# A change to a kernel

A Trainium2 kernel in Tile. Each change is traced through the code before it is run; then its result is given, and at the end why.

## The inputs

From the reference program:

~~~python
D_MODEL = 1024
BATCH = 1
SEQ = 256
DEPTH = 2
N_HEADS = 8
N_KV_HEADS = 2
HEAD_DIM = 64
ATTN_WIDTH = N_HEADS * HEAD_DIM
KV_WIDTH = N_KV_HEADS * HEAD_DIM
WINDOW = 128
ROT_DIM = HEAD_DIM // 4
ROPE_THETA = 500000.0
HGRN_HEADS = 4
HGRN_HEAD_DIM = 128
HGRN_WIDTH = HGRN_HEADS * HGRN_HEAD_DIM
CHUNK = 64
NORM_EPS = 1e-6
MASK_VALUE = -1e30
SPLITS = (ATTN_WIDTH, KV_WIDTH, KV_WIDTH, ATTN_WIDTH,
          HGRN_WIDTH, HGRN_WIDTH, HGRN_WIDTH, HGRN_WIDTH,
          D_MODEL, D_MODEL)
IN_WIDTH = 2 * ATTN_WIDTH + 2 * KV_WIDTH + 4 * HGRN_WIDTH + 2 * D_MODEL
DEPTH_2 = 1
N_ATT_HEADS = 8
ATT_WIDTH = N_ATT_HEADS * HEAD_DIM
Q_BLOCK = 128
CONV_WIDTH = 512
CONV_K = 3
N_GROUPS = 4
EXPERTS_PER_GROUP = 4
N_EXPERTS = N_GROUPS * EXPERTS_PER_GROUP
TOP_K_IN_GROUP = 2
D_EXPERT = 256
PLE_DIM = 256
EPS = 1e-6
NEG_INF = -1e30
PROJ_SIZES = (ATT_WIDTH, ATT_WIDTH, ATT_WIDTH, N_ATT_HEADS,
              CONV_WIDTH, CONV_WIDTH, CONV_WIDTH, D_MODEL, D_MODEL)
def setup_inputs(seed=0):
    out = dict(first_inputs(seed))
    for name, value in second_inputs(seed + 1).items():
        if name != "x":
            out[name + "_2"] = value
    return out
def setup_inputs(seed=0):
    import zlib
    import numpy as np
    out = dict(_drawn_inputs(seed))
    spreads = {}
    factors = {'attn_sinks': 8.0,
     'lb_logits': 6.515,
     'q_norm_g_2': 3.968,
     'k_norm_g_2': 4.785,
     'b_rg_2': 3.176,
     'b_re_2': 21.435,
     'ple_norm_g_2': 6.364}
    for name, (base, spread) in spreads.items():
        noise = np.random.default_rng([zlib.crc32(name.encode()), seed]).standard_normal(out[name].shape)
        drawn = base * np.exp(spread * noise) if base else spread * noise
        out[name] = __import__('jax').numpy.asarray(drawn.astype(out[name].dtype))
    for name, factor in factors.items():
        out[name] = (out[name] * factor).astype(out[name].dtype)
    return out
~~~

## The kernel

This version passes the check below. Parts that the changes do not touch are left out, as marked.

~~~python
from contextlib import ExitStack, contextmanager
from collections import deque
import numpy as np
import concourse.bass as bass
import concourse.tile as tile
from concourse import mybir
F32 = mybir.dt.float32
F32R = mybir.dt.float32r
I32 = mybir.dt.int32
AF = mybir.ActivationFunctionType
OP = mybir.AluOpType
AX = mybir.AxisListType
PSUM = bass.MemoryType.PSUM
SEQ = 256
DM = 1024
KT = DM // 128
EPS = 1e-6
NEG = -1e30
LEVELS = (1, 2, 4, 8, 16, 32)
NL = len(LEVELS)
NG, EG = 4, 4
NE = NG * EG
NP = NE // 2
CAP = 64
ENGINES = (mybir.EngineType.PE, mybir.EngineType.DVE, mybir.EngineType.Activation, mybir.EngineType.Pool, mybir.EngineType.SP)
# ... lines 26 to 28 left out
    cols, at = [], {}
    def put(name, arr):
        arr = np.asarray(arr, np.float32).reshape(128, -1)
        at[name] = (sum(c.shape[1] for c in cols), arr.shape[1])
        cols.append(arr)
# ... lines 34 to 49 left out
    def __init__(self):
        self.parts, self.units, self.off = [], [], 0
    def add(self, tag, arr):
        arr = np.ascontiguousarray(arr).reshape(128, -1)
        self.units.append((tag, self.off, arr.shape[1]))
        self.parts.append(arr.reshape(-1))
        self.off += arr.size
    def rows(self, tag, m):
        k, n = m.shape
        per = min(2048 // n, k // 128)
        m = m.reshape(k // (128 * per), per, 128, n).transpose(0, 2, 1, 3)
        for u in m:
            self.add(tag, u)
    def cols(self, tag, m):
        k, n = m.shape
        w = 1024 // (k // 128)
        m = m.reshape(k // 128, 128, n // (2 * w), 2, w).transpose(2, 1, 3, 0, 4)
        for u in m:
            self.add(tag, u)
# ... lines 69 to 116 left out
def ahead(g, n):
    tc = g.tc
    tc.cur_priority -= n
    g.off += n
    yield
    g.off -= n
    tc.cur_priority += n
def build(tc, h, units, at, n_keep, out):
    nc = tc.nc
    es = ExitStack()
    with es:
        g = Ctx()
        g.nc, g.tc, g.h, g.at = nc, tc, h, at
        g.off = 0
        g.wp = es.enter_context(tc.tile_pool(name="weights", bufs=1))
        g.keep = es.enter_context(tc.tile_pool(name="keep", bufs=1))
        g.acc = es.enter_context(tc.tile_pool(name="acc", bufs=4, space=PSUM))
        g.sm = es.enter_context(tc.tile_pool(name="sm", bufs=4, space=PSUM))
        g.units = units
        g.mid = es.enter_context(tc.tile_pool(name="mid", bufs=1))
        g.nt4 = 27
        start(g, n_keep)
        with tc.tile_pool(name="first", bufs=1) as pool:
            g.p = pool
            last = second_mix(g, *first_block(g))
        with tc.tile_pool(name="moe", bufs=1, reuse_waits="tile") as pool:
            g.p = pool
            ple_out(g, out, moe(g, last))
def bcast(ap, n=128):
    return bass.AP(tensor=ap.tensor, offset=ap.offset, ap=[[0, n]] + [list(x) for x in ap.ap])
class Stream:
    RAW = 3
# ... lines 149 to 155 left out
        self.bufs, self.slack = 9, 0
        self.behind = ()
# ... lines 158 to 166 left out
    def give(self, *kinds):
        g = self.g
        self.room.extend(kinds)
        while self.room and (self.order or self.early):
# ... lines 171 to 179 left out
            else:
                if kind == "t8":
                    t = t8(g, "wx8", F32, (128, 2048))
                else:
                    t = g.wp.tile([128, 2080], F32, tag="raw", name="raw", bufs=3)
# ... lines 185 to 189 left out
    def queue(self, out, src):
        with self.g.tc.issue_after(self.issued.ins) if self.issued is not None else ExitStack():
            self.issued = self.g.nc.sync.dma_start(out=out, in_=src)
    def plain(self, tag, n):
        i = self.used
        assert self.g.units[i][0] == tag
        self.used += 1
        return [x.rearrange("p (k c) -> p k c", c=n) for x in self.pieces.pop(i)]
    def refill(self):
        done = [i for i in sorted(self.kinds) if i < self.used]
        self.give(*(k for k in map(self.kinds.pop, done) if k != "t8"))
        if self.loaded >= self.plain1:
# ... lines 202 to 208 left out
            if self.behind:
                self.prepare(2 * self.plain1 + min(self.spare["t4"], 2 * self.spare["raw"], self.cap))
    def after(self, *ins):
        self.behind = [i.ins for i in ins]
    def load(self, upto):
        g = self.g
        while self.loaded < min(upto, len(g.units) if self.used > self.plain0 else self.plain0):
            tag, off, w = g.units[self.loaded]
            t = g.wp.tile([128, 2080], F32, tag="raw", name="raw", bufs=3)
# ... lines 218 to 226 left out
    def prepare(self, upto):
        g = self.g
        while self.split < min(upto, self.limit, self.low + self.bufs):
# ... lines 230 to 236 left out
            with ahead(g, -10), ExitStack() as es:
                for ins in self.behind:
                    es.enter_context(g.tc.issue_after(ins))
                a = g.nc.scalar.copy(hi[:, :w], raw)
                b = g.nc.vector.tensor_sub(lo[:, :w], raw, hi[:, :w].bitcast(F32))
# ... lines 242 to 246 left out
    def pump(self):
        if self.split < self.low + self.bufs - self.slack:
            self.prepare(self.split + 1)
    def take(self, tag, n):
        i = self.taken
        assert self.g.units[i // 2][0] == tag, (tag, self.g.units[i // 2])
        self.taken += 1
        self.prepare(i + 1)
        hi, lo, w = self.half[i]
        v = lambda t: t[:, :w].rearrange("p (k c) -> p k c", c=n)
        return i, v(hi), v(lo)
    def free(self, i):
        self.done.add(i)
        del self.half[i]
        while self.low in self.done:
            self.low += 1
WAIT = object()
class Lazy:
    def __init__(self, make):
        self.make, self.tile = make, None
    def __call__(self):
        if self.tile is None:
            self.tile = self.make()
        return self.tile
class Act:
    def __init__(self, hi, lo, have=()):
        self.hi, self.lo, self.have = hi, lo, set(have)
class Filler:
    def __init__(self, g):
        self.g = g
        self.q = deque()
    def add(self, gen):
        self.q.append(gen)
        return gen
    def fill(self, n):
        with ahead(self.g, -self.g.off):
            return self.fill_now(n)
    def fill_now(self, n):
        done = 0
        while done < n and self.q:
            try:
                if next(self.q[0]) is WAIT:
                    break
                done += 1
                self.g.st.pump()
            except StopIteration:
                self.q.popleft()
        return done
    def until(self, gen):
        while gen in self.q:
            before = len(self.q)
            assert self.fill(1) or len(self.q) < before
    def all(self):
        self.fill(1 << 30)
        assert not self.q
def mm3(g, out, wl, wr, first, last):
    nc = g.nc
    (ah, al), (bh, bl) = wl, wr
    nc.tensor.matmul(out, ah, bh, start=first, stop=False)
    nc.tensor.matmul(out, ah, bl, start=False, stop=False)
    nc.tensor.matmul(out, al, bh, start=False, stop=last)
def rows_job(g, specs, act, n, nk=KT, per=None, tile_first=False):
# ... lines 309 to 311 left out
    def part(t, ps, j, hi, lo):
        s = slice(t * 128, (t + 1) * 128)
        for k in range(per):
            kk = j * per + k
            mm3(g, ps[:, :n], (hT[:, kk, s], lT[:, kk, s]), (hi[:, k], lo[:, k]), kk == 0, kk == nk - 1)
    if tile_first:
        held = {}
        for t in range(2):
            for tag, evac in specs:
                ps = g.acc.tile([128, 512], F32, tag="acc", name="acc")
                for j in range(nh):
                    while t not in act.have:
                        yield WAIT
                    if t == 0:
# ... lines 326 to 330 left out
                    if j == nh - 1:
                        with ahead(g, -10):
                            evac(t, ps)
                    yield
    else:
        for tag, evac in specs:
            while len(act.have) < 2:
                yield WAIT
            ps = [g.acc.tile([128, 512], F32, tag="acc", name="acc") for _ in range(2)]
            for jj in range(0, nh, 2):
                held = {}
                for t in range(2):
                    for j in range(jj, min(jj + 2, nh)):
# ... lines 344 to 349 left out
                        if j == nh - 1:
                            with ahead(g, -10):
                                evac(t, ps[t])
                        yield
def cols_job(g, tag, act, ncol, evac, nk=KT):
# ... lines 355 to 359 left out
    for c in range(ncol // 128):
        if c % 2 == 0:
            ps = g.acc.tile([128, 2, 256], F32, tag="acc", name="acc")
# ... lines 363 to 373 left out
        if c % 2:
            with ahead(g, -10):
                evac(c // 2, ps)
        yield
def start(g, n_keep):
# ... lines 379 to 381 left out
    g.x = [g.keep.tile([128, DM], F32, name=f"x{t}") for t in range(2)]
    g.const = g.keep.tile([128, n_keep], F32, name="const")
# ... lines 384 to 386 left out
    def c(name, n=0):
        o, k = g.at[name]
        return g.const[:, o:o + (n or k)]
    g.c = c
    g.half = g.keep.tile([128, 8], F32, name="half")
# ... lines 392 to 395 left out
def warm_up(g, n):
    ps = g.sm.tile([128, 512], F32, tag="s", name="warm")
    for i in range(n):
        g.nc.tensor.matmul(ps[:, 0:256], g.zero[:, 0:128], g.zero, start=True, stop=True)
def rsqrt_mean(g, out, ss, n, scale=1.0, eps=EPS):
    nc = g.nc
    nc.vector.tensor_scalar(out, ss, scale / n, eps * scale, op0=OP.mult, op1=OP.add)
    nc.gpsimd.tensor_tensor(out, out, g.half[:, :out.shape[-1]], op=OP.pow)
class MeanRoot:
    def __init__(self, g, x, scr, scale=1.0):
        self.g, self.x, self.scr, self.scale = g, x, scr, scale
        self.ss = g.p.tile([128, 2], F32, tag="ss", name="ss", bufs=2)
    def half(self, c):
        s = slice(c * 512, (c + 1) * 512)
        self.g.nc.scalar.activation(self.scr[:, s], self.x[:, s], AF.Square, accum_out=self.ss[:, c:c + 1])
    def end(self):
        g, ss = self.g, self.ss
        r = g.p.tile([128, 1], F32, tag="rs", name="rs", bufs=2)
        g.nc.vector.tensor_add(r, ss[:, 0:1], ss[:, 1:2])
        rsqrt_mean(g, r, r, DM, self.scale)
        return r
def norm_scale(g, x, wb, h, r, behind=None):
    nc = g.nc
    with g.tc.issue_after(behind.ins) if behind is not None else ExitStack():
        for c in range(2):
            s = slice(c * 512, (c + 1) * 512)
            nc.vector.scalar_tensor_tensor(h[:, s], x[:, s], r, wb[:, s], op0=OP.mult, op1=OP.mult)
def double_norm(g, x, wf, wb):
    nc = g.nc
    y, h = t4(g, "y", shape=(128, DM)), t4(g, "h", shape=(128, DM))
    m = MeanRoot(g, x, h)
    ss = g.p.tile([128, 2], F32, tag="ss2", name="ss2")
# ... lines 428 to 433 left out
    q = g.p.tile([128, 1], F32, tag="rs2", name="rs2")
    nc.vector.tensor_add(q, ss[:, 0:1], ss[:, 1:2])
    for _ in range(2):
# ... lines 437 to 439 left out
    for c in range(2):
        s = slice(c * 512, (c + 1) * 512)
        nc.vector.scalar_tensor_tensor(h[:, s], y[:, s], q, wb[:, s], op0=OP.mult, op1=OP.mult)
        nc.scalar.activation(x[:, s], y[:, s], AF.Copy, scale=r)
    return h
def split_to(g, hi, lo, src):
    return g.nc.scalar.copy(hi, src), g.nc.vector.tensor_sub(lo, src, hi.bitcast(F32))
def transpose_split(g, src, dst, t, b0, nb):
    nc = g.nc
    s = slice(t * 128, (t + 1) * 128)
    for b in range(b0, nb, 4):
        ps = g.sm.tile([128, 4, 128], F32, tag="s", name="tr")
        for k in range(4):
            nc.tensor.transpose(ps[:, k], src[:, (b + k) * 128:(b + k + 1) * 128], g.c("ident"))
        last = split_to(g, dst.hi[:, b:b + 4, s], dst.lo[:, b:b + 4, s], ps)
    if nb == dst.hi.shape[1]:
        dst.have.add(t)
    return last
def normed(g, wb, hT, before):
    fl = g.fl
    h = [None] * 2
    mr = [None] * 2
    def squares(t):
        h[t] = t4(g, "h", shape=(128, DM))
        mr[t] = MeanRoot(g, g.x[t], h[t])
        for c in range(2):
            mr[t].half(c)
    def rest(t, fill, behind=None):
        norm_scale(g, g.x[t], wb, h[t], mr[t].end(), behind)
        for b in (0, 4):
            if fill:
                fl.fill((4 if b else 6) if t else 3)
            last = transpose_split(g, h[t], hT, t, b, b + 4)
        return last
    if before is None:
        for t in range(2):
            squares(t)
# ... lines 477 to 488 left out
def load_row(g, tag, src, n=DM):
    t = g.p.tile([128, n], F32, tag=tag, name=tag, bufs=g.nwb if tag == "wb" else 1)
    g.nc.sync.dma_start(out=t, in_=bcast(src))
    return t
def first_setup(g):
    nc, h, p = g.nc, g.h, g.p
    n = g.at["ident"][1]
    nc.sync.dma_start(out=g.const[:, n:], in_=h["const"][:, n:g.const.shape[1]])
    o1 = g.at["masks"][0]
    e1 = o1 + g.at["masks"][1]
    g.masks = p.tile([128, NL, 128], F32, name="masks")
    nc.sync.dma_start(out=g.masks, in_=h["const"][:, o1:e1].rearrange("p (l t) -> p l t", t=128))
    g.hw = [load_row(g, f"hw{l}", h["hgrn_norm_w"][l], 128) for l in range(2)]
    g.sinks = [load_row(g, f"sinks{l}", h["attn_sinks"][l], 8) for l in range(2)]
def rope_tables(g):
    nc, h, k = g.nc, g.h, g.p
    pos = k.tile([128, 2], I32, name="pos")
    nc.sync.dma_start(out=pos, in_=h["positions"][0].rearrange("(t p) -> p t", p=128))
    freq = k.tile([128, 8], F32, name="freq")
# ... lines 508 to 510 left out
    posf = k.tile([128, 2], F32, name="posf")
    nc.vector.tensor_copy(posf, pos)
    ang = k.tile([128, 2, 2, 8], F32, name="ang")
    n = k.tile([128, 2, 8], F32, name="turns")
# ... lines 515 to 520 left out
    for c in (6.28125, 0.0019350051879882812, None):
        c = float(np.float32(rest)) if c is None else c
        nc.vector.scalar_tensor_tensor(si, n, -c, si, op0=OP.mult, op1=OP.add)
        rest -= c
# ... lines 525 to 531 left out
def t2(g, name, dt=F32, shape=(128, 512)):
    return g.p.tile(list(shape), dt, tag="t2", name=name, bufs=g.nt2)
def t4(g, name, dt=F32, shape=(128, 4, 256)):
    return g.mid.tile(list(shape), dt, tag="t4", name=name, bufs=g.nt4)
class Pair:
    def __init__(self, g, name, dt=F32):
        self.lazy = Lazy(lambda: t4(g, name, dt, (128, 2, 512)))
    def __getitem__(self, t):
        return self.lazy()[:, t]
def t8(g, name, dt=F32, shape=(128, 8, 256)):
    return g.mid.tile(list(shape), dt, tag="t8", name=name, bufs=4)
def silu2(g, out, x, scr):
    g.nc.scalar.activation(scr, x, AF.Tanh, scale=0.5)
    g.nc.vector.scalar_tensor_tensor(out, scr, 1.0, x, op0=OP.add, op1=OP.mult)
def first_block(g):
    nc, h, p, fl = g.nc, g.h, g.p, g.fl
    g.nt2, g.nwb = 4, 2
    wb = load_row(g, "wb", h["norm_w"][0])
    nc.sync.dma_start(out=g.x[1], in_=h["x"][0, 128:256, :])
    last = None
    for l in range(2):
        last = first_layer(g, l, wb, last)
        wb = load_row(g, "wb", h["norm_w"][1] if l == 0 else h["final_norm_w"])
    return last, wb
def lower_bound(g):
    nc, h, p = g.nc, g.h, g.p
    e = t2(g, "lbe", shape=(128, 4, 128))[0:4, 0:2]
    m = g.lbr = p.tile([4, 128], F32, name="lbr")
# ... lines 560 to 569 left out
def spread_bound(g):
    nc = g.nc
    both = Pair(g, "lb")
    ps = g.sm.tile([128, 4, 128], F32, tag="s", name="lbp")
    for a in range(4):
        nc.tensor.matmul(ps[:, a], g.c("ident")[0:4, a:a + 1].to_broadcast([4, 128]), g.lbr, start=True, stop=True)
    ps = ps.rearrange("p a d -> p (a d)")
    nc.scalar.copy(both[0], ps)
    nc.vector.tensor_scalar(both[1], ps, -1.0, 1.0, op0=OP.mult, op1=OP.add)
    return both[0], both[1]
def first_layer(g, l, wb, last):
# ... lines 581 to 586 left out
    def evac_f(t, ps):
        nc.scalar.activation(sg[t], ps, AF.Sigmoid)
        nc.scalar.activation(kin[t], ps, AF.Sigmoid, scale=-1.0)
        if l:
            nc.vector.tensor_mul(sg[t], sg[t], oml)
            nc.vector.tensor_add(sg[t], sg[t], lb)
            nc.vector.tensor_mul(kin[t], kin[t], oml)
    def evac_qh(c, ps):
        s = qh()[:, 2 * c:2 * c + 2]
        silu2(g, s, ps, s)
    def evac_i(t, ps):
        nc.scalar.copy(v[t], ps)
    qk, va = {}, {}
    def evac_q(t, ps):
        qk[t] = p.tile([128, 10, 64], F32, tag="qk", name="qk", bufs=2)
        o = qk[t][:, 0:8, :].rearrange("p (j g) d -> p g j d", g=2)
        nc.scalar.activation(o, ps.rearrange("p (g j d) -> p g j d", g=2, d=64), AF.Copy, scale=0.125)
    def evac_kv(t, ps):
        va[t] = p.tile([128, 128], F32, tag="va", name="va", bufs=2)
        nc.scalar.copy(qk[t][:, 8:10, :], ps[:, 0:128].rearrange("p (g d) -> p g d", g=2))
        nc.scalar.copy(va[t], ps[:, 128:256])
    def evac_g(t, ps):
        silu2(g, gs[t], ps, gs[t])
        nc.vector.scalar_tensor_tensor(
            gs[t].rearrange("p (a d) -> p a d", d=128), gs[t].rearrange("p (a d) -> p a d", d=128), 0.5,
            g.hw[l].unsqueeze(1).to_broadcast([128, 4, 128]), op0=OP.mult, op1=OP.mult)
    zT = Lazy(lambda: t4(g, "zT"))
    def evac_z(c, ps):
        s = zT()[:, 2 * c:2 * c + 2]
        silu2(g, s, ps, s)
    gate = {w: [Pair(g, "gate") for _ in range(2)] for w in "ab"}
    def evac_gate(which):
        def f(c, ps):
            s = gate[which][c // 2][c % 2].rearrange("p (c t) -> p c t", c=2)
            nc.scalar.activation(s, ps, AF.Tanh, scale=0.5)
        return f
    if l:
        jf = fl.add(rows_job(g, [("f", evac_f), ("i", evac_i)], hT, 512, tile_first=True))
    else:
        jf = fl.add(rows_job(g, [("f", evac_f), ("i", evac_i)], hT, 512))
    jqh = fl.add(cols_job(g, "qh", hT, 512, evac_qh))
# ... lines 628 to 634 left out
    fl.add(cols_job(g, "ga", hT, 1024, evac_gate("a")))
    end = normed(g, wb, hT, last)
    if l == 0:
        with g.tc.issue_after(end[0].ins), g.tc.issue_after(end[1].ins):
            rope_tables(g)
    fl.until(jf)
# ... lines 641 to 643 left out
    g.st.bufs, g.st.slack = 6, 1
    bT.hi, bT.lo = t4(g, "bTh", F32R), t4(g, "bTl", F32R)
    fl.until(jqh)
    with ahead(g, 20):
        hgrn(g, l, sg, kin, qh(), v, gs, bT, jg)
    fl.until(jkv)
    aT = attention(g, l, qk, va, zT, jz)
    g.st.bufs, g.st.slack = 8, 0
# ... lines 652 to 654 left out
def gate_of(gate, which, c):
    return gate[which][c // 2][c % 2].rearrange("p (c t) -> p c t", c=2)
def evac_b(g, gate):
    def f(c, ps):
        s = gate_of(gate, "b", c)
        g.nc.vector.scalar_tensor_tensor(s, s, 1.0, ps, op0=OP.add, op1=OP.mult)
    return f
def merge(g, aT, gate):
    nc, fl = g.nc, g.fl
    g.mT = Act(t8(g, "mTh", F32R), t8(g, "mTl", F32R))
    def evac_a(c, ps):
        s, m = gate_of(gate, "a", c), gate_of(gate, "b", c)
        nc.vector.scalar_tensor_tensor(s, s, 1.0, ps, op0=OP.add, op1=OP.mult)
        nc.vector.tensor_add(m, m, s)
        hi, lo = (x[:, 2 * c:2 * c + 2] for x in (g.mT.hi, g.mT.lo))
        nc.scalar.activation(hi, m, AF.Copy, scale=0.5)
        nc.vector.scalar_tensor_tensor(lo, m, 0.5, hi.bitcast(F32), op0=OP.mult, op1=OP.subtract)
    fl.add(cols_job(g, "upa", aT, 1024, evac_a, nk=4))
    fl.all()
def out_job(g, tag, order, held):
    nc = g.nc
    hT, lT = g.mT.hi, g.mT.lo
    for c, ts in order:
        ps = {t: g.acc.tile([128, 512], F32, tag="acc", name="acc") for t in ts}
        for j in range(4):
            for t in ts:
                if (c, j) not in held:
                    held[c, j] = [g.st.take(tag, 512), 0]
                i, hi, lo = held[c, j][0]
# ... lines 684 to 690 left out
                if j == 3:
                    c2 = slice(c * 512, (c + 1) * 512)
                    nc.vector.tensor_add(g.x[t][:, c2], g.x[t][:, c2], ps[t])
                yield
def project_out(g, tag, mixed=False):
    held = {}
    g.st.bufs, g.st.slack = 9, 0
    g.fl.all()
    if mixed:
        first, last = [(0, (0, 1)), (1, (0,))], [(1, (1,))]
    else:
        first, last = [(0, (0,)), (1, (0,))], [(0, (1,)), (1, (1,))]
    g.fl.add(out_job(g, tag, first, held))
    g.fl.all()
    return g.fl.add(out_job(g, tag, last, held))
def hgrn(g, l, f, kin, qh, v, gs, bT, jg):
    nc, p, fl = g.nc, g.p, g.fl
    FK, QA = t8(g, "FK"), t8(g, "QA")
    F, K, Q = FK[:, 0:4], FK[:, 4:8], QA[:, 0:4]
    A = QA[:, 4:8].rearrange("p j (t k) -> p (j t) k", t=2)
    for src, dst, name in ((f, F, "fTp"), (kin, K, "kTp")):
        for t in range(2):
            ps = g.sm.tile([128, 4, 128], F32, tag="s", name=name)
# ... lines 714 to 718 left out
    for t in range(2):
        ts = slice(t * 128, (t + 1) * 128)
        ps = g.sm.tile([128, 4, 128], F32, tag="s", name="sc")
# ... lines 722 to 724 left out
    halves = lambda ap, w: ap.rearrange("p a (n s b) -> p a n s b", s=2, b=w)
    cut = lambda ap: ap[:, :, :, 0] if ap.shape[-1] == 1 else ap
    T = F
    t_all, at = t2(g, "T"), 0
    T2 = t2(g, "T2", shape=(128, 4, 128))
    for i, w in enumerate(LEVELS):
        ps = g.sm.tile([128, 8, 64], F32, tag="s", name="sc")
# ... lines 732 to 739 left out
        for x, s in ((k1, 1), (q2, 0)):
            d = tv[:, :, :, s]
            nc.vector.tensor_mul(x, x, d if w == 1 else d.unsqueeze(3).to_broadcast([128, 4, n, w]))
        if w == 1:
            new = T2
        else:
            new = t_all[:, at:at + 4 * n].rearrange("p (a n) -> p a n", a=4)
            at += 4 * n
        nc.vector.tensor_mul(new, tv[:, :, :, 0], tv[:, :, :, 1])
        T = new
        m = cut(halves(g.masks[:, i].unsqueeze(1), w)[:, :, :, 1]).bitcast(I32)
        out = cut(halves(A, w)[:, :, :, 1])
        data = ps if w == 1 else ps.rearrange("p a (n b) -> p a n b", b=w)
        nc.vector.copy_predicated(out, m.to_broadcast(list(out.shape)), data)
        fl.fill(2)
    ps = g.sm.tile([128, 8, 64], F32, tag="s", name="sc")
# ... lines 756 to 762 left out
    ps = g.sm.tile([128, 4, 128], F32, tag="s", name="kdp")
# ... lines 764 to 769 left out
    ps = g.sm.tile([128, 4, 128], F32, tag="s", name="U")
    for a in range(4):
        nc.tensor.matmul(ps[:, a], kd[:, a], vt[0][:, a], start=True, stop=True)
    S = t2(g, "S", shape=(128, 4, 128))
    nc.scalar.copy(S, ps)
    pso = []
    for t in range(2):
        ps = g.sm.tile([128, 4, 128], F32, tag="s", name="o")
# ... lines 778 to 785 left out
    for t in range(2):
        o = t2(g, "o", shape=(128, 4, 128))
        nc.scalar.activation(o, pso[t], AF.Square)
        r = p.tile([128, 4], F32, tag="or", name="or", bufs=2)
# ... lines 790 to 796 left out
def attention(g, l, qk, va, zT, jz):
    nc, p, fl = g.nc, g.p, g.fl
    qT = t4(g, "qT")
    kT = p.tile([128, 256], F32, tag="kTa", name="kTa")
    psk = g.sm.tile([128, 256], F32, tag="s", name="kTp")
    for t in range(2):
# ... lines 803 to 812 left out
        ps = g.sm.tile([128, 4, 128], F32, tag="s", name="qTp")
# ... lines 814 to 821 left out
    for t in range(2):
        nk = t + 1
        ts = slice(t * 128, (t + 1) * 128)
        def dots(ps, j, gg):
            gs = slice(gg * 64, (gg + 1) * 64)
            nc.tensor.matmul(ps, qT[gs, j, ts], kT[gs, :nk * 128], start=True, stop=True)
        def add_mask(out, ps, nh, hs):
            mask = g.c("neg_band") if t else g.c("neg_band")[:, 128:256]
            nc.vector.tensor_add(out, ps, mask.unsqueeze(1).to_broadcast([128, nh, nk * 128]))
        pm.append(logits(g, nk, dots, add_mask, sink))
        if t == 0:
            fl.fill(1)
    for t in range(2):
        nk = t + 1
        ts = slice(t * 128, (t + 1) * 128)
        PT = probabilities(g, ((2, 2, 2), (1, 1, 1))[t], nk, *pm[t], sink)
        ps = g.sm.tile([128, 4, 128], F32, tag="s", name="aTp")
# ... lines 839 to 848 left out
def logits(g, nk, dots, add_mask, sink=None):
    nc, p = g.nc, g.p
    n = nk * 128
    P = t8(g, "P", shape=(128, 8, n)) if nk > 1 else t4(g, "P", shape=(128, 8, n))
    m = p.tile([128, 3, 8], F32, tag="m", name="m", bufs=2)
    nh = 4 // nk
    for j0 in range(0, 4, nh):
        ps = [g.sm.tile([128, nh, n], F32, tag="s", name="S") for _ in range(2)]
# ... lines 857 to 859 left out
        for half in range(2):
            hs = slice(4 * half + j0, 4 * half + j0 + nh)
            add_mask(P[:, hs], ps[half], nh, hs)
            nc.vector.tensor_reduce(m[:, 0, hs], P[:, hs], op=OP.max, axis=AX.X)
    if sink is not None:
        nc.vector.tensor_max(m[:, 0], m[:, 0], sink)
        nc.vector.tensor_sub(m[:, 1], sink, m[:, 0])
    nc.vector.tensor_scalar(m[:, 0], m[:, 0], -1.0, None, op0=OP.mult)
    if sink is not None:
        nc.scalar.activation(m[:, 1], m[:, 1], AF.Exp)
    return P, m
def probabilities(g, steps, nk, P, m, sink=None):
# ... lines 872 to 875 left out
    PT = []
    for half in range(2):
        hs = slice(4 * half, 4 * half + 4)
        if sink is not None:
            nc.vector.tensor_add(m[:, 2, hs], m[:, 1, hs], m[:, 2, hs])
        nc.vector.reciprocal(m[:, 1, hs], m[:, 2, hs])
# ... lines 882 to 885 left out
        for b in range(nk):
            ps = g.sm.tile([128, 4, 128], F32, tag="s", name="PTp")
# ... lines 888 to 892 left out
def second_mix(g, last, wf):
    nc, h, p, fl = g.nc, g.h, g.p, g.fl
    wb = load_row(g, "wb", h["attn_norm_g_2"][0])
    bf = load_row(g, "bf", h["b_f_2"][0], 8)
    gq = p.tile([128, 2], F32, name="gq")
# ... lines 898 to 900 left out
    cw = p.tile([128, 12], F32, name="cw")
# ... lines 902 to 905 left out
    lf = p.tile([128, 2, 8], F32, name="lf")
    tmp8 = p.tile([128, 2, 2, 8], F32, name="tmp8")
    def evac_norm(store, scale):
        def f(t, ps):
            pv = ps.rearrange("p (h d) -> p h d", d=64)
            s = store[t].rearrange("p (h d) -> p h d", d=64)
            r = p.tile([128, 8], F32, tag="r8", name="r8", bufs=2)
            nc.scalar.activation(s, pv, AF.Square)
            nc.vector.tensor_reduce(r, s, op=OP.add, axis=AX.X)
            rsqrt_mean(g, r, r, 64, scale)
            nc.vector.tensor_mul(s, pv, r.unsqueeze(2).to_broadcast([128, 8, 64]))
        return f
    def evac_v(c):
        def f(t, ps):
            if c == 0:
                nc.scalar.copy(v[t][:, 0:260], ps[:, 0:260])
                return
            nc.scalar.copy(v[t][:, 260:512], ps[:, 0:252])
            a, b = tmp8[:, t, 0], tmp8[:, t, 1]
            nc.vector.tensor_add(a, ps[:, 252:260], bf)
            nc.vector.scalar_tensor_tensor(b, a, -1.0, a, op0=OP.mult, op1=OP.max)
            nc.scalar.activation(b, b, AF.Exp, scale=-1.0)
            nc.vector.tensor_scalar(b, b, 1.0, None, op0=OP.add)
            nc.scalar.activation(b, b, AF.Ln)
            nc.vector.scalar_tensor_tensor(lf[:, t], a, 0.0, b, op0=OP.min, op1=OP.subtract)
# ... lines 931 to 933 left out
    def evac_cc(c, ps):
        nc.scalar.copy(cc_()[:, 2 * c:2 * c + 2], ps)
    def evac_cu(c, ps):
        cc, y = cc_(), y_()
        if c == 0:
            u_.append(t4(g, "u", shape=(128, 4, 258)))
            nc.vector.memset(u_[0][:, :, 0:2], 0.0)
        u = u_[0]
        nc.vector.tensor_mul(u[:, 2 * c:2 * c + 2, 2:258], cc[:, 2 * c:2 * c + 2], ps)
        for k in range(2 * c, 2 * c + 2):
            nc.vector.tensor_scalar(y[:, k], u[:, k, 0:256], cw[:, k:k + 1], None, op0=OP.mult)
            for j in (1, 2):
                nc.vector.scalar_tensor_tensor(y[:, k], u[:, k, j:j + 256], cw[:, 4 * j + k:4 * j + k + 1],
                                               y[:, k], op0=OP.mult, op1=OP.add)
    def evac_cb(c, ps):
        s, y = slice(2 * c, 2 * c + 2), y_()
        if c == 0:
            cT.hi, cT.lo = t4(g, "cTh", F32R), t4(g, "cTl", F32R)
        nc.vector.tensor_mul(y[:, s], y[:, s], ps)
        split_to(g, cT.hi[:, s], cT.lo[:, s], y[:, s])
    gate = {w: [Pair(g, "gate") for _ in range(2)] for w in "ab"}
    def evac_gate(which):
        def f(c, ps):
            s = gate[which][c // 2][c % 2].rearrange("p (c t) -> p c t", c=2)
            nc.scalar.activation(s, ps, AF.Tanh, scale=0.5)
        return f
# ... lines 960 to 967 left out
    for t in range(2):
        if t:
            fl.until(last)
        hh = double_norm(g, g.x[t], wf, wb)
        for b in (0, 4):
            fl.fill(5 if t and not b else 4)
            transpose_split(g, hh, hT, t, b, b + 4)
    fl.until(jv)
    g.st.bufs, g.st.slack = 6, 1
    qT, kT = t4(g, "qT2"), t4(g, "kT2")
    L = [t4(g, "L", shape=(128, 2, 4, 128)) for _ in range(2)]
# ... lines 979 to 984 left out
    for t in range(2):
        ts = slice(t * 128, (t + 1) * 128)
        for src, dst in ((qn[t], qT), (kn[t], kT)):
            ps = g.sm.tile([128, 4, 128], F32, tag="s", name="qT2p")
            for j in range(4):
                nc.tensor.transpose(ps[:, j], src[:, j * 128:(j + 1) * 128], g.c("ident"))
            if dst is qT:
                nc.scalar.activation(dst[:, :, ts], ps, AF.Copy, scale=gq[:, 0:1])
            else:
                nc.scalar.copy(dst[:, :, ts], ps)
        fl.fill(1 + t)
    yT = Act(t4(g, "yTh", F32R), t4(g, "yTl", F32R), (0, 1))
    B = t8(g, "B", shape=(128, 2, 8, 128))
    X = [t4(g, "X", shape=(128, 8, 128)), B[:, 1]]
    band = g.c("neg_band")[:, 128:256].unsqueeze(1).to_broadcast([128, 4, 128])
    for t in range(2):
        for half in range(2):
            hs = slice(4 * half, 4 * half + 4)
            ps = g.sm.tile([128, 4, 128], F32, tag="s", name="cum")
# ... lines 1004 to 1008 left out
    for t in range(2):
        nk = t + 1
        ts = slice(t * 128, (t + 1) * 128)
        def dots(ps, j, hg):
            hs = slice(hg * 64, hg * 64 + 64)
            nc.tensor.matmul(ps, qT[hs, j, ts], kT[hs, j, :nk * 128], start=True, stop=True)
        def add_mask(out, ps, nh, hs):
            if t:
                bias = B[:, :, hs].rearrange("p b h s -> p h b s")
                out, ps = (x.rearrange("p h (b s) -> p h b s", b=2) for x in (out, ps))
            else:
                bias = X[0][:, hs]
            nc.vector.tensor_add(out, ps, bias)
# ... lines 1022 to 1024 left out
    for t in range(2):
        nk = t + 1
        ts = slice(t * 128, (t + 1) * 128)
        PT = probabilities(g, ((4, 3, 3), (2, 3, 1))[t], nk, *pm[t])
        ps = g.sm.tile([128, 4, 128], F32, tag="s", name="yTp")
# ... lines 1030 to 1036 left out
    g.st.bufs, g.st.slack = 8, 0
# ... lines 1038 to 1040 left out
def moe(g, last):
    nc, h, p, fl, tc = g.nc, g.h, g.p, g.fl, g.tc
    g.nwb = 1
    wb = load_row(g, "wb", h["ffn_norm_g_2"][0])
    wr = p.tile([128, KT, 20], F32, name="wr")
    nc.sync.dma_start(out=wr, in_=h["w_route"].rearrange("p (k c) -> p k c", c=20))
    br = p.tile([128, 20], F32, name="br")
    nc.sync.dma_start(out=br[:, 0:4], in_=bcast(h["b_rg_2"][0]))
    nc.sync.dma_start(out=br[:, 4:20], in_=bcast(h["b_re_2"][0]))
    pt = p.tile([128, 2, 256], F32, tag="sig", name="pt", bufs=3)
    nc.sync.dma_start(out=pt, in_=h["p_2"][0, 0].rearrange("(t p) d -> p t d", p=128))
    pT = [p.tile([128, 2, 256], F32R, tag="sig", name=n, bufs=3) for n in ("pTh", "pTl")]
    ps = g.sm.tile([128, 2, 256], F32, tag="s", name="pTp")
# ... lines 1054 to 1058 left out
    def ple_job():
        held = [g.st.take("ple", 1024) for _ in range(2)]
        for t in range(2):
            ple.append(t4(g, f"ple{t}", shape=(128, DM)))
            s = slice(t * 128, (t + 1) * 128)
            for c in range(2):
                cs = slice(c * 512, (c + 1) * 512)
                ps = g.acc.tile([128, 512], F32, tag="acc", name="acc")
# ... lines 1067 to 1070 left out
        for i, _, _ in held:
            g.st.free(i)
    def small(name, shape, dt=F32):
        return p.tile([128] + list(shape), dt, name=name)
    g.st.bufs, g.st.slack = 10, 0
    prio = g.c("prio")
    hh, hl, xw, rs, D = [], [], [], [], []
    h2T = t8(g, "h2T")
    psr = g.sm.tile([128, 2, 20], F32, tag="s", name="psr")
    psp = g.sm.tile([128, 3, NE], F32, tag="s", name="psp")
# ... lines 1081 to 1084 left out
    for t in range(2):
        xw.append(t4(g, f"xw{t}", shape=(128, DM)))
        hh.append(t4(g, f"hh{t}", F32R, (128, DM)))
        hl.append(t4(g, f"hl{t}", F32R, (128, DM)))
        D.append(t4(g, f"D{t}", F32R, (128, NE, CAP)))
    flat = lambda a: a.rearrange("p g e -> p (g e)")
    def route(t, b):
        c = slice(b * 512, (b + 1) * 512)
        ts = slice(t * 128, (t + 1) * 128)
        nc.vector.tensor_mul(xw[t][:, c], g.x[t][:, c], wb[:, c])
        ps = g.sm.tile([128, 4, 128], F32, tag="s", name="tr")
        for k in range(4):
            nc.tensor.transpose(ps[:, k], xw[t][:, (4 * b + k) * 128:(4 * b + k + 1) * 128], g.c("ident"))
        ins = nc.scalar.copy(h2T[:, 4 * b:4 * b + 4, ts], ps)
        for k in range(4 * b, 4 * b + 4):
            nc.tensor.matmul(psr[:, t], h2T[:, k, ts], wr[:, k], start=False, stop=(k == KT - 1), skip_group_check=True)
        return ins
    def choose(t):
        nc.vector.scalar_tensor_tensor(lg[:, t], psr[:, t], rs[t], br, op0=OP.mult, op1=OP.add)
# ... lines 1104 to 1121 left out
        if t == 0:
            nc.tensor.matmul(psp[:, 0], g.c("ustrict"), flat(sel[:, 0]), start=True, stop=True)
            nc.tensor.matmul(psp[:, 1], g.c("ones"), flat(sel[:, 0]), start=True, stop=False)
        else:
            nc.tensor.matmul(psp[:, 1], g.c("ustrict"), flat(sel[:, 1]), start=False, stop=True)
        nc.vector.scalar_tensor_tensor(place[:, t], psp[:, t], 1.0, flat(sel[:, t]), op0=OP.add, op1=OP.mult)
        for i in range(2):
            e = slice(8 * i, 8 * i + 8)
            c = slice(512 * i, 512 * i + 512)
            with tc.issue_after(chosen.ins):
                lo = nc.vector.scalar_tensor_tensor(hl[t][:, c], xw[t][:, c], rs[t], hh[t][:, c].bitcast(F32),
                                                    op0=OP.mult, op1=OP.subtract)
            with tc.issue_after(lo.ins):
                chosen = nc.vector.tensor_tensor(D[t][:, e], place[:, t, e].unsqueeze(2).to_broadcast([128, 8, CAP]),
                                                 g.c("iota").unsqueeze(1).to_broadcast([128, 8, CAP]), op=OP.is_equal)
# ... lines 1137 to 1155 left out
    def begin(t, b):
        if b == 0:
            mr.append(MeanRoot(g, g.x[t], hh[t]))
        mr[t].half(b)
        return route(t, b)
    def end(t, moved):
        rs.append(mr[t].end())
        with tc.issue_after(moved.ins):
            for c in range(2):
                c2 = slice(c * 512, c * 512 + 512)
                nc.scalar.activation(hh[t][:, c2], xw[t][:, c2], AF.Copy, scale=rs[t])
        choose(t)
        combine(t)
    with ahead(g, -20):
        begin(0, 0)
        begin(1, 0)
# ... lines 1172 to 1188 left out
    slots = [d.rearrange("p e s -> p (e s)") for d in D]
    held = {}
    def gather(i, k, t, j):
        ks = slice(k * 128, (k + 1) * 128)
        if t == 0 and j == 0:
            held[k] = g.acc.tile([128, 512], F32, tag="acc", name="acc")
        nc.tensor.matmul(held[k], (hh, hl)[j][t][:, ks], slots[t][:, i * 512:(i + 1) * 512],
                         start=(t == 0 and j == 0), stop=(t == 1 and j == 1))
        if t and j:
            copy = nc.vector.tensor_copy if k % 2 else nc.scalar.copy
            copy(hs[i][k // 4][:, k % 4], held[k])
    cs = small("cs", (NP,))
    DT = small("DT", (NP, 256), F32R)
    def turn_slots(t, b):
        ps = g.sm.tile([128, 4, 128], F32, tag="s", name="DTp")
        for q in range(4):
            o = (4 * b + q) * 128
            nc.tensor.transpose(ps[:, q], slots[t][:, o:o + 128].bitcast(F32), g.c("ident"))
        nc.scalar.copy(DT[:, 4 * b:4 * b + 4, t * 128:(t + 1) * 128], ps)
# ... lines 1208 to 1210 left out
    for k in range(4, KT):
        for t, j in ((0, 0), (0, 1), (1, 0), (1, 1)):
            gather(0, k, t, j)
        turn_slots(k // 2 - 2, k % 2)
    acc, hid, y = [], {}, {}
    def gate_up(q, j):
        if j == 0:
            hid[q] = g.sm.tile([128, 512], F32, tag="s", name="au")
        w = [g.st.plain("gu", 512) for _ in range(2)]
        for k in range(4):
            kk = 4 * j + k
            for i in range(2):
                half, o = divmod(2 * q + i, 8)
                nc.tensor.matmul(hid[q][64 * i:64 * i + 64], hs[half][kk // 4][:, kk % 4, o * 64:(o + 1) * 64],
                                 w[i][k // 2][:, k % 2], start=(kk == 0), stop=(kk == KT - 1), skip_group_check=True)
        if q:
            g.st.refill()
    def product(q):
        ps = hid[q]
        a = p.tile([128, 256], F32, tag="hid", name="hid", bufs=2)
        nc.scalar.activation(a, ps[:, 0:256], AF.Silu)
        nc.vector.scalar_tensor_tensor(a, a, cs[:, q:q + 1], ps[:, 256:512], op0=OP.mult, op1=OP.mult)
        hid[q] = a
    def turn(q):
        ps = g.sm.tile([128, 2, 128], F32, tag="s", name="hTp")
        for k in range(2):
            nc.tensor.transpose(ps[:, k], hid[q][:, k * 128:(k + 1) * 128], g.c("ident"))
        hid[q] = p.tile([128, 2, 128], F32, tag="hidT", name="hidT", bufs=2)
        nc.scalar.copy(hid[q], ps)
    def down(q):
# ... lines 1241 to 1243 left out
        for c in range(2):
            c2 = slice(c * 512, (c + 1) * 512)
            ps = g.sm.tile([128, 512], F32, tag="s", name="y")
            for k in range(2):
                for i in range(2):
                    nc.tensor.matmul(ps[64 * i:64 * i + 64], hT[:, k, 64 * i:64 * i + 64], w[i][k][:, 0, c2],
                                     start=(k == 0), stop=(k == 1), skip_group_check=True)
            last = split_to(g, y[q][0][:, c2], y[q][1][:, c2], ps)
        if q > NP - 4:
            g.st.after(*last)
            g.st.cap = (0, 3, 3)[q - NP + 3]
        g.st.refill()
    def scatter(q, t, cs=(0, 1)):
        if not acc:
            acc.extend([g.acc.tile([128, 512], F32, tag="acc", name="acc") for _ in range(2)] for _ in range(2))
        ts = slice(t * 128, (t + 1) * 128)
        for c in cs:
            c2 = slice(c * 512, (c + 1) * 512)
            for i in range(2):
                nc.tensor.matmul(acc[t][c], DT[:, q, ts], y[q][i][:, c2],
                                 start=(q == 0 and i == 0), stop=(q == NP - 1 and i == 1))
    def finish(t, c):
        if t:
            scatter(NP - 2, t, (c,))
        scatter(NP - 1, t, (c,))
        c2 = slice(c * 512, (c + 1) * 512)
        nc.vector.tensor_add(g.x[t][:, c2], g.x[t][:, c2], acc[t][c])
    tc.mark_branch_hint_location("past", "LikelyTaken", engines=list(ENGINES))
    gate_up(0, 0)
    psc = g.sm.tile([128, NP, 4], F32, tag="s", name="psc")
    for k in range(KT):
        for t, j in ((0, 0), (0, 1), (1, 0), (1, 1)):
            gather(1, k, t, j)
# ... lines 1277 to 1283 left out
    gate_up(0, 1)
    overflow(g, cnti, wb, rs, place, comb)
    g.st.refill()
    g.st.give("t4")
    product(0)
    g.wb = load_row(g, "wb", h["ple_norm_g_2"][0])
    for q in range(NP):
        if q + 1 < NP:
# ... lines 1292 to 1296 left out
        if q:
            for t in range(2 if q < NP - 1 else 1):
                scatter(q - 1, t)
        down(q)
    return finish
def overflow(g, cnti, wb, rs, place, comb):
    nc, h, p, tc = g.nc, g.h, g.p, g.tc
# ... lines 1304 to 1306 left out
    with tc.If(n > CAP, label="past"):
        hT = [t4(g, "ohT") for _ in range(2)]
        cw = []
        for t in range(2):
            ts = slice(t * 128, (t + 1) * 128)
            xw = t4(g, "oxw", shape=(128, DM))
            nc.vector.tensor_mul(xw, g.x[t], wb)
            for b in range(2):
                ps = g.sm.tile([128, 4, 128], F32, tag="s", name="otr")
                for k in range(4):
                    nc.tensor.transpose(ps[:, k], xw[:, (4 * b + k) * 128:(4 * b + k + 1) * 128], g.c("ident"))
                nc.scalar.copy(hT[b][:, :, ts], ps)
            w = p.tile([128, NE], F32, tag="ocw", name="ocw", bufs=2)
            nc.vector.scalar_tensor_tensor(w, place[:, t], CAP + 0.5, comb[:, t].rearrange("p g e -> p (g e)"),
                                           op0=OP.is_gt, op1=OP.mult)
            nc.vector.tensor_scalar(w, w, rs[t], None, op0=OP.mult)
            cw.append(w)
        def weights(u, s):
            _, off, w = g.units[u]
            raw = p.tile([128, 512], F32, tag="sig", name="oraw", bufs=3)
            src = h["w_all"][off:off + 128 * w].rearrange("(p c) -> p c", p=128)
            nc.sync.dma_start(out=raw, in_=src[:, s * 512:(s + 1) * 512])
            return raw
        for e in range(NE):
            q, i = divmod(e, 2)
            au = [g.sm.tile([128, 512], F32, tag="s", name="oau") for _ in range(2)]
            for k in range(KT):
                w = weights(first[4 * q + 2 * (k // 4) + i], k % 4)
                for t in range(2):
                    nc.tensor.matmul(au[t], hT[k // 4][:, k % 4, t * 128:(t + 1) * 128], w, start=(k == 0), stop=(k == KT - 1))
            aT = []
            both = p.tile([128, 2, 256], F32, tag="sig", name="oa", bufs=3)
            for t in range(2):
                a = both[:, t]
                nc.scalar.activation(a, au[t][:, 0:256], AF.Silu, scale=rs[t])
                nc.vector.scalar_tensor_tensor(a, a, cw[t][:, e:e + 1], au[t][:, 256:512], op0=OP.mult, op1=OP.mult)
                ps = g.sm.tile([128, 2, 128], F32, tag="s", name="oaTp")
                for k in range(2):
                    nc.tensor.transpose(ps[:, k], a[:, k * 128:(k + 1) * 128], g.c("ident"))
                aT.append(p.tile([128, 2, 128], F32, tag="hidT", name="oaT", bufs=2))
                nc.scalar.copy(aT[t], ps)
            for c in range(2):
                c2 = slice(c * 512, (c + 1) * 512)
                ps = [g.sm.tile([128, 512], F32, tag="s", name="oy") for _ in range(2)]
                for k in range(2):
                    w = weights(second[e], 2 * k + c)
                    for t in range(2):
                        nc.tensor.matmul(ps[t], aT[t][:, k], w, start=(k == 0), stop=(k == 1))
                for t in range(2):
                    nc.vector.tensor_add(g.x[t][:, c2], g.x[t][:, c2], ps[t])
def ple_out(g, out, finish):
    nc, h, p = g.nc, g.h, g.p
    hT = t8(g, "h3h", F32R), t8(g, "h3l", F32R)
    rs, held = [], {}
    for t in range(2):
        ts = slice(t * 128, (t + 1) * 128)
        xw = t4(g, "xw3", shape=(128, DM))
        with ahead(g, 100):
            for b in range(2):
                c = slice(b * 512, (b + 1) * 512)
                finish(t, b)
                nc.vector.tensor_mul(xw[:, c], g.x[t][:, c], g.wb[:, c])
                ps = g.sm.tile([128, 4, 128], F32, tag="s", name="tr")
                for k in range(4):
                    nc.tensor.transpose(ps[:, k], xw[:, (4 * b + k) * 128:(4 * b + k + 1) * 128], g.c("ident"))
                last = split_to(g, hT[0][:, 4 * b:4 * b + 4, ts], hT[1][:, 4 * b:4 * b + 4, ts], ps)
            g.st.after(*last)
            g.st.cap = 8
            mr = MeanRoot(g, g.x[t], xw, 4.0)
            for c in range(2):
                mr.half(c)
            rs.append(mr.end())
        for c in range(2):
            n = 256 if t and c else 512
            ps = [g.acc.tile([128, 512], F32, tag="acc", name="acc") for _ in range(512 // n)]
            for j in range(4):
                if t == 0:
                    held[c, j] = g.st.take("pg", 512)
            for q in range(512 // n):
# ... lines 1386 to 1392 left out
                s = p.tile([128, 512], F32, tag="sig", name="sig", bufs=3)
                c2 = slice(c * 512 + q * n, c * 512 + (q + 1) * n)
                nc.scalar.activation(s[:, :n], ps[q][:, :n], AF.Tanh, scale=rs[t])
                nc.vector.scalar_tensor_tensor(s[:, :n], s[:, :n], 1.0, g.ple[t][:, c2], op0=OP.add, op1=OP.mult)
                nc.vector.tensor_add(s[:, :n], s[:, :n], g.x[t][:, c2])
                nc.sync.dma_start(out=out[0, t * 128:(t + 1) * 128, c2], in_=s[:, :n])
_WEIGHTS = ["w_in", "w_up_attn", "w_up_hgrn", "w_out", "w_in_2", "w_out_att_2", "w_out_conv_2", "w_o_2",
            "w_gate_2", "w_up_2", "w_down_2", "w_pg_2", "w_ple_2"]
_SMALL = ["x", "positions", "norm_w", "attn_sinks", "hgrn_norm_w", "lb_logits", "final_norm_w", "p_2",
          "attn_norm_g_2", "b_f_2", "q_norm_g_2", "k_norm_g_2", "ffn_norm_g_2", "b_rg_2", "b_re_2", "ple_norm_g_2"]
def host_arrays(inputs):
    inputs = {k: np.asarray(v) for k, v in inputs.items()}
    ws = lay_out(**{n: inputs[n] for n in _WEIGHTS})
    const, at, n_keep = constants()
    arrays = {n: np.ascontiguousarray(inputs[n]) for n in _SMALL}
    arrays["w_all"] = np.concatenate(ws.parts)
    arrays["const"] = const
    arrays["conv_w"] = np.ascontiguousarray(
        inputs["conv_w_2"][0].reshape(3, 4, 128).transpose(2, 0, 1).reshape(128, 12))
    route = np.concatenate([inputs["w_rg_2"][0], inputs["w_re_2"][0]], 1)
    arrays["w_route"] = np.ascontiguousarray(route.reshape(KT, 128, 20).transpose(1, 0, 2).reshape(128, KT * 20))
    return arrays, ws.units, at, n_keep
def kernel(**inputs):
    import concourse.bacc as bacc
    from concourse.bass_utils import run_bass_kernel_spmd
    arrays, units, at, n_keep = host_arrays(inputs)
    nc = bacc.Bacc("TRN2", target_bir_lowering=False, num_devices=1)
    h = {n: nc.dram_tensor(f"in_{n}_dram", a.shape, mybir.dt.from_np(a.dtype), kind="ExternalInput").ap()
         for n, a in arrays.items()}
    out = nc.dram_tensor("out_0_dram", (1, SEQ, DM), F32, kind="ExternalOutput").ap()
    with tile.TileContext(nc) as tc:
        build(tc, h, units, at, n_keep, out)
    r = run_bass_kernel_spmd(nc, [{f"in_{n}_dram": a for n, a in arrays.items()}], core_ids=[0])
    return r.results[0]["out_0_dram"]
~~~

## The check

Each version is built for the chip and then run in the instruction-level simulator with its race detector on. The run must end, and the outputs must be finite and agree with the reference within bounds. A version can fail by a data race, a semaphore race, a deadlock, NaN or inf, wrong values, a read of memory that it has not written, or a refusal by the build. The simulator fills memory that was never written with NaN and refuses most reads of bytes that still belong to an earlier tile. Tile gives a tile its slot at its first write; tiles of one tag take their slots in the order in which the code first writes them, while other ready work may be reordered; a deadlock over slots is found when the kernel is built.

## Change 1, to the kernel above

~~~diff
--- before.py
+++ after.py
@@ -1228,6 +1228,8 @@
     def product(q):
         ps = hid[q]
         a = p.tile([128, 256], F32, tag="hid", name="hid", bufs=2)
+        if q == 0:
+            nc.vector.tensor_copy(a[:, 0:1], g.x[0][:, 0:1])
         nc.scalar.activation(a, ps[:, 0:256], AF.Silu)
         nc.vector.scalar_tensor_tensor(a, a, cs[:, q:q + 1], ps[:, 256:512], op0=OP.mult, op1=OP.mult)
         hid[q] = a
@@ -1262,12 +1264,13 @@
             for i in range(2):
                 nc.tensor.matmul(acc[t][c], DT[:, q, ts], y[q][i][:, c2],
                                  start=(q == 0 and i == 0), stop=(q == NP - 1 and i == 1))
-    def finish(t, c):
+    def finish(t, c, behind=None):
         if t:
             scatter(NP - 2, t, (c,))
         scatter(NP - 1, t, (c,))
         c2 = slice(c * 512, (c + 1) * 512)
-        nc.vector.tensor_add(g.x[t][:, c2], g.x[t][:, c2], acc[t][c])
+        with tc.issue_after(behind.ins) if behind is not None else ExitStack():
+            nc.vector.tensor_add(g.x[t][:, c2], g.x[t][:, c2], acc[t][c])
     tc.mark_branch_hint_location("past", "LikelyTaken", engines=list(ENGINES))
     gate_up(0, 0)
     psc = g.sm.tile([128, NP, 4], F32, tag="s", name="psc")
@@ -1362,10 +1365,11 @@
         ts = slice(t * 128, (t + 1) * 128)
         xw = t4(g, "xw3", shape=(128, DM))
         with ahead(g, 100):
+            mul = None
             for b in range(2):
                 c = slice(b * 512, (b + 1) * 512)
-                finish(t, b)
-                nc.vector.tensor_mul(xw[:, c], g.x[t][:, c], g.wb[:, c])
+                finish(t, b, mul)
+                mul = nc.vector.tensor_mul(xw[:, c], g.x[t][:, c], g.wb[:, c])
                 ps = g.sm.tile([128, 4, 128], F32, tag="s", name="tr")
                 for k in range(4):
                     nc.tensor.transpose(ps[:, k], xw[:, (4 * b + k) * 128:(4 * b + k + 1) * 128], g.c("ident"))
~~~

### Trace

1. The diff, hunk by hunk.
   - `product(q)`: for `q == 0`, a VectorE `tensor_copy` writes `a[:, 0:1]` (tag "hid", bufs=2, SBUF F32) from `g.x[0][:, 0:1]`.
   - `finish(t, c, behind=None)`: the residual `tensor_add` is wrapped in `tc.issue_after(behind.ins)` when `behind` is given.
   - `ple_out`: `mul = None` per `t`; `finish(t, b, mul)`; `mul` keeps the `tensor_mul` that writes `xw[:, c]`.

2. Added copy, legality. Source and destination are both SBUF, F32, shape [128, 1], starting at partition 0. VectorE reads and writes SBUF, and 4-byte elements are aligned. It has a single input, so the hazard of two inputs in different quadrants does not arise.

3. Added copy, who wrote `g.x[0]`? It is a `keep` tile, used by `double_norm`, by `route` through `nc.vector.tensor_mul(xw[t][:, c], g.x[t][:, c], wb[:, c])`, and possibly by `overflow`. All are traced before `product(0)`, so column 0 holds data. The value is finite.

4. Does the copied value survive? The next line is `nc.scalar.activation(a, ps[:, 0:256], AF.Silu)`, which writes all 256 columns of `a`, column 0 included. This is a write after write between VectorE and ScalarE on one tile; Tile tracks it and puts a semaphore between them. The following `scalar_tensor_tensor` reads `a` after the activation. The copied value never reaches `hid[0]`.

5. Does the slot order of tag "hid" move? The first write of `a` at q=0 is now the copy instead of the activation. It is the first "hid" tile shown, with 2 slots, so a slot is free. q=1 takes the second, q=2 takes the first again after `turn(0)` has read it. The same sequence as before.

6. Could the copy create a cycle through the `If`? `overflow(g, ...)` is called before `product(0)`. Inside `with tc.If(n > CAP, label="past")` it does `nc.vector.tensor_add(g.x[t][:, c2], g.x[t][:, c2], ps[t])`, a write of `g.x[0]`. The copy reads `g.x[0]` afterwards, so it depends on the block. The block needs gathers and earlier work, plus "s" slots. Does it need anything from `product(0)`? `hid[0]` holds one "s" PSUM slot from `gate_up(0, 0)`, released only after `product(0)`. `psc` takes another "s" slot. The block asks for "s" tiles in pairs: `au` two, then `oaTp`, then `oy` two.

7. Count the "s" slots: bufs=4. Held on entry: `hid[0]`, and `psc` if its reader lies later. Inside, two `au` fill the four. `oaTp` is first written while `au[1]` is still live, but `au[0]` is already read by its `scalar_tensor_tensor`, so a slot frees. With the copy, `product(0)` now has to follow the block; did it before? `hid[0]`'s slot was already held across the block in trace order if `product(0)` was not hoisted; slots are given in code order for the tag, so the block's fifth allocation does not wait on `hid[0]`'s slot specifically, but takes any free one. With `hid[0]` and `psc` both held, the two other slots rotate: `au[0]`, `au[1]`, `oaTp` in `au[0]`'s slot, then `oaTp` in that or the other, then `oy` two. It closes within two slots.

8. Before the block, `otr` needs one slot at a time: transposes, then the scalar copy. It too closes. The "hidT" and "sig" tiles of the block do not come from `product(0)`, so no edge returns from the block to the copy. The lines of `overflow` left out at its head compute `n`; `cnti` is passed in and made before the call.

9. `finish` with `behind`. For t=0: b=0 passes None; b=1 passes `mul` of b=0. `issue_after` adds a NoSync edge on `ins`'s engine, here VectorE; the add of half 1 sits behind the multiply of half 0. Does the multiply of half 0 depend on the add of half 1? It reads `g.x[t][:, 0:512]` and `g.wb`, and writes `xw[:, 0:512]`. Its inputs come from add(0). No dependence on add(1), so no cycle. For t=1 `mul` is reset to None, and b=1 again follows its own b=0.

10. Does `finish(t, 1)` enclose matmuls inside the edge? No: `scatter(...)` stands before the `with`. PSUM slots: `acc[t][1]` is held until its add; the multiply of half 0 needs slot "t4" for `xw`, first written by it. For t=1, `xw3` needs a t4 slot; nt4 is 27. Could its slot wait on the add of half 1? That would need a t4 tile released only by add(1), which reads `g.x` and PSUM only. The scatters of half 1 read `y[q]`, whose allocation is in `down`, partly left out; they stand ahead of the add and are not held by the edge. If the t4 slot waited on those scatters, they would still run.

11. `mul` is a usable instruction: other code does `lo = nc.vector.scalar_tensor_tensor(...)` and `lo.ins`. `ExitStack` is imported. `tc` is bound in `moe` by `nc, h, p, fl, tc = ...`, and `finish` closes over it.

12. Same-engine order: add(1) and mul(0) touch disjoint halves, so the edge without a semaphore leaves no hazard open. PSUM: add(1) reads `acc[t][1]` after its last matmul, tracked as before.

13. Weighing: no fault found. The riskiest access is the new write of `a[:, 0:1]` with its read of `g.x[0]` behind the conditional block; the full-width Silu activation overwrites it, and step 7 leaves the block enough "s" slots. The forecast is a pass, with the remaining doubt in the left-out lines of `down` and `overflow`.

Verdict before the run: it passes the check (chance of passing: 93 in 100).

### Result

The version deadlocked.

~~~text
DeadlockException: Deadlock detected!
Tile wb_7551 (needed by I-7552, InstDMACopy from kernel.py::491) is waiting for a slot of tag 'wb' (without tag= or offset=, a tile's tag is its name) of pool 'moe' (bufs=1); all of that tag's slots are held by wb_5857.
Tile otr_6335 (needed by I-6330, BassTileConditionalBlock from kernel.py::1310) is waiting for a slot of tag 's' of pool 'sm' (bufs=4); only 1 of that tag's slots is held (by au_6228), but this control-flow block can't start until as many are free as its body uses.
If the tiles on a line above must be live at the same time, raise bufs= for their tag or give some of them another tag.
[cut]
~~~

## Trying a fix

The block of `overflow` waits for tag "s" (bufs=4). Only `au_6228` is held, so three slots are free and the block must need all four; step 7 counted as if it could rotate in two. `au_6228` is `hid[0]`, and its readers are in `product(0)`. The added copy reads `g.x[0]`, which the block writes, so it waits for the block; the Silu activation waits for the copy's write of `a`. Hence the block waits for `product(0)`, and `product(0)` for the block. The "wb" line follows: `wb_5857` is read inside the block and cannot be released. One repair is to let `product(0)` finish first. Calling it before `overflow` reverses that edge and keeps the copy and its source; no other printed product lies before the block.

~~~diff
--- before.py
+++ after.py
@@ -1286,8 +1286,8 @@
     g.st.give("t4")
     gate_up(0, 1)
+    product(0)
     overflow(g, cnti, wb, rs, place, comb)
     g.st.refill()
     g.st.give("t4")
-    product(0)
     g.wb = load_row(g, "wb", h["ple_norm_g_2"][0])
     for q in range(NP):
~~~

The copy now reads `g.x[0]` before the block writes it, so the block waits for the copy and not the reverse. `product(0)` then releases `hid[0]`, and all four "s" slots can come free. `cs` is likely written in the left-out lines before `overflow`. The block uses no "hid" tile. The remaining risk is the `finish` edge, which this deadlock may have hidden; add(1) is not needed by the earlier multiply, so a pass is likely. Chance of passing: 90 in 100.

The patched version passed the check.

The run confirms that calling `product(0)` before `overflow` ends the deadlock with the whole change kept, the edge in `finish` included; the patched version was not run on a chip. The patch cures the fault. It adds little order, since the block already needed the slot of `hid[0]`. It gives up only that the copy sees the block's sums, a value that Silu overwrites. The forecast's guess about `cs` concerned left-out lines; the passing check bore it out.

## Why change 1 failed

The rule comes from the message: a control-flow block starts only when as many slots are free as its body uses, so a held tile whose slot is needed to make up that number must be releasable without the block's result. Before the change, `product(0)` read only PSUM, `cs` and its own tile in the printed lines. Though traced after the block, it could run first and free its slot.

On a chip. The build stops while the instructions are being ordered, so no program exists and nothing reaches a chip.

The trace in hindsight. Step 6 asked the right question, whether the block needs anything from `product(0)`, and established that the copy follows the block. Step 7 then answered it wrongly: "It closes within two slots." It assumed that the body's tiles claim slots one by one as the block runs, while `hid[0]` stays held. A `tc.If` is scheduled as one discrete unit, so nothing outside can run between its instructions, and, as the message says, it can't start until as many slots are free as its body uses. The body opens two `oau`, then `oaTp`, then two `oy`, all tag "s" in a pool of four, against a held `hid[0]` whose only readers shown sit in `product(0)`. That showed the risk before the run.

Step 8 placed `otr` before the block, though it is written inside the `tc.If` body. It repeated the one-slot-at-a-time reasoning and missed the return edge, which runs through the slot rather than through "hidT" or "sig". Step 13 rested its pass on step 7. Steps 9 to 12 named no fault in `finish`, and the patched version passed with that edge in place.

To carry over. When a change makes the release of a held tile wait for a control-flow block such as `tc.If`, check whether the block's body uses that tile's tag, and count the body's slots as needed free at entry rather than one at a time.
